# A change to a kernel

A Trainium2 kernel in Tile. Each change is traced through the code before it is run; then its result is given, and at the end why.

## The inputs

From the reference program:

~~~python
D_MODEL = 1024
BATCH = 1
SEQ = 1024
DEPTH = 2
N_EVEN = (DEPTH + 1) // 2
N_ODD = DEPTH // 2
CHUNK = 64
EPS = 1e-6
RET_HEADS = 4
RET_DV = D_MODEL // 2 // RET_HEADS
RET_DK = RET_DV
ROPE_BASE = 10000.0
GLA_HEADS = 4
GLA_DV = D_MODEL // 2 // GLA_HEADS
GLA_DK = GLA_DV // 2
GLA_RANK = 16
GLA_TAU = 16.0
AB_SIZES = (RET_HEADS * RET_DK, RET_HEADS * RET_DK, RET_HEADS * RET_DV, RET_HEADS * RET_DV,
            GLA_HEADS * GLA_DK, GLA_HEADS * GLA_DK, GLA_HEADS * GLA_DV, GLA_HEADS * GLA_DV,
            GLA_RANK)
AB_IN = sum(AB_SIZES)
HGRN_DK = 128
HGRN_HEADS = D_MODEL // HGRN_DK
HGRN_DV = D_MODEL // HGRN_HEADS
C_IN = 4 * D_MODEL
D_FF = ((8 * D_MODEL // 3 + 255) // 256) * 256
N_EXPERTS = 8
TOP_K = 2
EXPERT_FF = 7 * D_MODEL // 2
OUT_SCALE = (2 * DEPTH) ** -0.5
kernel_name = "hybrid_retnet_gla_hgrn2_moe_trunk"
_drawn_inputs = setup_inputs
def setup_inputs(seed: int = 0) -> dict:
    key = jax.random.key(seed)
    ks = jax.random.split(key, 24)
    f32 = jnp.float32
    def nrm(k, shape, scale):
        return jax.random.normal(k, shape, f32) * scale
    def gain(k, shape):
        return 1.0 + 0.02 * jax.random.normal(k, shape, f32)
    ds = D_MODEL ** -0.5
    return {
        "x": nrm(ks[0], (BATCH, SEQ, D_MODEL), 1.0),
        "positions": jnp.broadcast_to(jnp.arange(SEQ, dtype=jnp.int32), (BATCH, SEQ)),
        "norm_mix_g": gain(ks[1], (DEPTH, D_MODEL)),
        "norm_ffn_g": gain(ks[2], (DEPTH, D_MODEL)),
        "final_norm_g": gain(ks[3], (D_MODEL,)),
        "ab_w_in": nrm(ks[4], (N_EVEN, D_MODEL, AB_IN), ds),
        "gla_w_a2": nrm(ks[5], (N_EVEN, GLA_RANK, GLA_HEADS * GLA_DK), GLA_RANK ** -0.5),
        "gla_b_a2": nrm(ks[6], (N_EVEN, GLA_HEADS * GLA_DK), 0.1),
        "ret_norm_g": gain(ks[7], (N_EVEN, RET_DV)),
        "gla_norm_g": gain(ks[8], (N_EVEN, GLA_DV)),
        "ab_w_out": nrm(ks[9], (N_EVEN, D_MODEL, D_MODEL), ds * OUT_SCALE),
        "ffn_w_gate": nrm(ks[10], (N_EVEN, D_MODEL, D_FF), ds),
        "ffn_w_up": nrm(ks[11], (N_EVEN, D_MODEL, D_FF), ds),
        "ffn_w_down": nrm(ks[12], (N_EVEN, D_FF, D_MODEL), D_FF ** -0.5 * OUT_SCALE),
        "hgrn_lb_logits": nrm(ks[13], (DEPTH, HGRN_HEADS * HGRN_DK), 0.1),
        "c_w_in": nrm(ks[14], (N_ODD, D_MODEL, C_IN), ds),
        "hgrn_norm_g": gain(ks[15], (N_ODD, HGRN_DV)),
        "c_w_out": nrm(ks[16], (N_ODD, D_MODEL, D_MODEL), ds * OUT_SCALE),
        "moe_router": nrm(ks[17], (N_ODD, D_MODEL, N_EXPERTS), ds),
        "moe_w_gate": nrm(ks[18], (N_ODD, N_EXPERTS, D_MODEL, EXPERT_FF), ds),
        "moe_w_up": nrm(ks[19], (N_ODD, N_EXPERTS, D_MODEL, EXPERT_FF), ds),
        "moe_w_down": nrm(ks[20], (N_ODD, N_EXPERTS, EXPERT_FF, D_MODEL), EXPERT_FF ** -0.5 * OUT_SCALE),
    }
def setup_inputs(seed=0):
    import zlib
    import numpy as np
    out = dict(_drawn_inputs(seed))
    spreads = {}
    factors = {'norm_mix_g': 2.733,
     'final_norm_g': 8.992,
     'gla_b_a2': 3.401,
     'ret_norm_g': 22.076,
     'gla_norm_g': 22.535,
     'hgrn_lb_logits': 6.533,
     'hgrn_norm_g': 26.876,
     'norm_ffn_g': 8.0}
    for name, (base, spread) in spreads.items():
        noise = np.random.default_rng([zlib.crc32(name.encode()), seed]).standard_normal(out[name].shape)
        drawn = base * np.exp(spread * noise) if base else spread * noise
        out[name] = __import__('jax').numpy.asarray(drawn.astype(out[name].dtype))
    for name, factor in factors.items():
        out[name] = (out[name] * factor).astype(out[name].dtype)
    return out
~~~

## The kernel

This version passes the check below. Parts that the changes do not touch are left out, as marked.

~~~python
import math
from contextlib import ExitStack, contextmanager
import numpy as np
import concourse.bass as bass
import concourse.tile as tile
from concourse import mybir
from concourse.masks import make_identity
F32 = mybir.dt.float32
F32R = mybir.dt.float32r
I32 = mybir.dt.int32
U32 = mybir.dt.uint32
U8 = mybir.dt.uint8
AF = mybir.ActivationFunctionType
OP = mybir.AluOpType
PSUM = bass.MemoryType.PSUM
T = 1024
D = 1024
HT = 512
P = 128
KB = D // P
D_FF = 2816
E_FF = 3584
N_EXP = 8
CAP = 288
TR = 96
CAPS = (256, 288, 284, 280, 272, 264, 256, 256)
BASE = [sum(CAPS[:r]) for r in range(N_EXP + 1)]
N_MAIN = BASE[N_EXP]
MAX_MORE = 3
N_X = 7
N_ROWS = N_MAIN + N_X * CAP
I_MORE = N_EXP * CAP
I_SPARE = I_MORE + N_X * CAP
N_IDX = -(-(I_SPARE + 2 * T) // P) * P
TILES_SEEN = 6
EPS = 1e-6
LEVELS = (1, 2, 4, 8, 16, 32, 64)
BUFS = {"s": 2, "row": 2, "vg": 4, "xr": 3, "hn": 4, "mxl": 2}
C_DEC, C_QDEC, C_KDEC, C_INV, C_BEF, C_MASK = 0, 512, 1024, 1028, 1029, 1157
N_MASK = P + 64 * 7
def shape_constants():
# ... lines 42 to 51 left out
    qdec = np.tile(np.exp((j[None, :] + 1.0) * lg[:, None]).reshape(1, -1), (P, 1))
# ... lines 53 to 55 left out
    f32 = np.concatenate([(dec * sc).reshape(P, -1), qdec, kdec * sc,
                          np.tile(inv, 2)[:, None],
# ... lines 58 to 60 left out
class Trunk:
    def __init__(self, tc, ins, consts, scratch, out):
        self.tc, self.nc = tc, tc.nc
        self.i, self.c, self.s, self.out = ins, consts, scratch, out
        self.n = 0
        self.late = []
        self.hold = ()
    def nm(self, base):
        self.n += 1
        return f"{base}{self.n}"
    def pool(self, name, bufs=1, psum=False, **kw):
        kw |= dict(space=PSUM) if psum else {}
        return self.tc.tile_pool(name=self.nm(name), bufs=bufs, reuse_waits="tile", **kw)
    def t(self, pool, shape, tag, bufs=None, dt=F32):
        return pool.tile(shape, dt, name=self.nm(tag), tag=tag, bufs=bufs or BUFS.get(tag))
    def pj(self, shape):
        return self.t(self.pp, shape, "pj")
    def dn(self, shape):
        return self.t(self.pp, shape, "dn")
    def defer(self, ticks, f, *a):
        self.late.append([ticks, f, a])
    def tick(self):
        for e in self.late:
            e[0] -= 1
        go = [e for e in self.late if e[0] <= 0]
        self.late = [e for e in self.late if e[0] > 0]
        with self.tc.issue_after(self.last_mm.ins):
            for _, f, a in go:
                f(*a)
    def flush(self):
        while self.late:
            self.tick()
    def bcast_rows(self, ap, n, parts=P):
        return bass.AP(tensor=ap.tensor, offset=ap.offset, ap=[[0, parts], [1, n]])
    def unit(self, src, pool=None):
        nc = self.nc
        if pool is None:
            pool = self.wps[self.wn % len(self.wps)]
            self.wn += 1
        wp, nst, nhl = pool
        shape = [P, src.shape[1], src.shape[2]]
        st = self.t(wp if nst else self.wps[0][0], shape, "wst", nst or self.wps[0][1])
        nc.sync.dma_start(st, src)
        hi, lo = (self.t(wp, shape, t, nhl, F32R) for t in ("whi", "wlo"))
        with ExitStack() as behind:
            for ins in self.hold:
                behind.enter_context(self.tc.issue_after(ins.ins))
            act = nc.scalar.activation(hi, st, AF.Copy)
            dve = nc.vector.tensor_tensor(lo, st, hi.bitcast(F32), op=OP.subtract)
        self.mark = act, dve
        return hi, lo
    def piece(self, w, c0, n=256, rows=4):
        wv = w.rearrange("(k p) c -> p k c", p=P)
        return [self.unit(wv[:, k:k + rows, c0:c0 + n]) for k in range(0, KB, rows)]
    def mm3(self, ps, l, r, start, stop):
        mm = self.nc.tensor.matmul
        mm(ps, l[0], r[0], start=start, stop=False)
        mm(ps, l[0], r[1], start=False, stop=False)
        self.last_mm = mm(ps, l[1], r[0], start=False, stop=stop)
    def fm(self, pc, banks, xs):
        for u in range(2):
            for b in range(2):
                for n, x in enumerate(xs):
                    for k in range(4):
                        w = [a[:, k, b * P:(b + 1) * P] for a in pc[u]]
                        self.mm3(banks[b][n], w, [a[:, 4 * u + k, :] for a in x],
                                 u == 0 and k == 0, u == 1 and k == 3)
    def tm(self, ps, x, t, pc, order=None):
        rows = KB // len(pc)
        order = order or range(KB)
        for k in order:
            s = slice(t * P, (t + 1) * P)
            self.mm3(ps, [a[:, k, s] for a in x], [a[:, k % rows, :] for a in pc[k // rows]],
                     k == order[0], k == order[-1])
    def rstd(self, ss, n, parts=P):
        nc = self.nc
        r = self.t(self.cp, [P, 4], "rstd", 6)[:parts, :n]
        nc.gpsimd.tensor_scalar(r, ss, 1.0, EPS, op0=OP.mult, op1=OP.add)
        self.last_pow = nc.gpsimd.tensor_tensor(r, r, self.mhalf[:parts, :n], op=OP.pow)
        return r
    def norm_rows(self, pool, tag, h, gain, parts=P):
        nc = self.nc
        hn = self.t(pool, [P, D], tag)[:parts]
        ss = self.t(self.cp, [P, 1], "ss1", 4)[:parts]
        nc.scalar.activation(hn, h, AF.Square, scale=1.0 / 32.0, accum_out=ss)
        r = self.rstd(ss, 1, parts)
        nc.vector.scalar_tensor_tensor(hn, h, r, gain[:parts], op0=OP.mult, op1=OP.mult)
        return hn
    def rows_to_fm(self, ptile, rows, dst, t, blocks=((0, 4, 1.0), (4, 4, 1.0))):
        nc = self.nc
        for b, n, gain in blocks:
            ps = ptile([P, 4, P])[:, :n, :]
            for k in range(n):
                nc.tensor.transpose(ps[:, k, :], rows[:, (b + k) * P:(b + k + 1) * P], self.ident)
            hi, lo = (a[:, b:b + n, t * P:(t + 1) * P] for a in dst)
            nc.scalar.activation(hi, ps, AF.Copy, scale=gain)
            nc.vector.scalar_tensor_tensor(lo, ps, gain, hi.bitcast(F32), op0=OP.mult, op1=OP.subtract)
    def half(self):
        return tuple(self.t(self.hnp, [P, KB, HT], t, 2, F32R) for t in ("xhi", "xlo"))
    def gain_rows(self, pool, tag, ap):
        g = self.t(pool, [P, D], tag)
        self.nc.sync.dma_start(g, self.bcast_rows(ap, D))
        return g
    def build(self, upto=9):
        nc, tc = self.nc, self.tc
        with ExitStack() as ctx:
# ... lines 167 to 170 left out
            self.ident = cp.tile([P, P], F32, name="ident")
            make_identity(nc, self.ident)
            self.mhalf = cp.tile([P, 4], F32, name="mhalf")
# ... lines 174 to 193 left out
    def small_loads(self):
        nc, cp, i = self.nc, self.cp, self.i
        self.hgain = cp.tile([P, 3], F32, name="hgain")
        for n, k in enumerate(("ret_norm_g", "gla_norm_g", "hgrn_norm_g")):
            nc.sync.dma_start(self.hgain[:, n:n + 1], i[k].rearrange("o p -> p o"))
        self.lgt = cp.tile([P, 2, 8], F32, name="lgt")
        nc.sync.dma_start(self.lgt, i["hgrn_lb_logits"].rearrange("l (h p) -> p l h", p=P))
    def lower_bound(self):
        nc, cp, lgt = self.nc, self.cp, self.lgt
        m = cp.tile([P, 8], F32, name="lbm")
        nc.vector.tensor_tensor(m, lgt[:, 0], lgt[:, 1], op=OP.max)
        e = cp.tile([P, 2, 8], F32, name="lbe")
# ... lines 206 to 210 left out
        self.lb = cp.tile([P, 8], F32, name="lb")
        nc.vector.tensor_tensor(self.lb, e[:, 1], m, op=OP.mult)
        self.oml = cp.tile([P, 8], F32, name="oml")
        nc.vector.tensor_scalar(self.oml, self.lb, -1.0, 1.0, op0=OP.mult, op1=OP.add)
        self.omls = cp.tile([P, 8], F32, name="omls")
        nc.vector.tensor_scalar(self.omls, self.oml, P ** -0.5, None, op0=OP.mult)
    @contextmanager
    def mix_pool(self, layer):
        with self.pool("att") as self.ap:
            self.layer = layer
            self.mk = self.ap.tile([P, N_MASK], U8, name=f"mk{layer}")
            self.A = [self.ap.tile([P, 8, P], F32, name=f"A{layer}_{n}", tag=f"A{n}") for n in range(2)]
            yield
    def att_consts(self):
        nc = self.nc
        mf = self.t(self.ap, [P, N_MASK], "row", 1 + self.layer)
        nc.sync.dma_start(mf, self.c["f32"][:, C_MASK:])
        nc.gpsimd.tensor_copy(self.mk, mf)
        for a in self.A:
            nc.gpsimd.memset(a, 0.0)
    def qk(self):
        return self.t(self.ap, [P, T], "qk", (4, 5)[self.layer])
    def qq(self):
        return self.t(self.ap, [P, 2, T + T // 2], "qq", 2 - self.layer)
    def proj_fm(self, w, c0, x, evac):
        pc = self.piece(w, c0)
        banks = [[self.pj([P, HT]) for _ in range(2)] for _ in range(2)]
        self.fm(pc, banks, x)
        evac(banks)
    def proj_tm(self, w, c0, x, dst, func, pc=None):
        pc = pc or self.piece(w, c0)
        for t in range(8):
            ps = self.pj([P, 256])
            self.tm(ps, x[t // 4], t % 4, pc)
            self.nc.scalar.activation(dst[t // 4][:, t % 4, :], ps, func)
    def vg(self):
        return [self.t(self.ap, [P, 4, 256], "vg", 4) for _ in range(2)]
    def ck(self, t, c):
        return t[:, c * P:(c + 1) * P]
    def scores_gated(self, units):
        nc = self.nc
        def rows():
            for u in units:
                for Q, p0, p1, a in u["Q"]:
                    yield u, Q, p0, p1, self.A[a]
        def mask(a, n, shape):
            m = self.mk[:, a:a + n]
            return m[:, None, :].to_broadcast([P] + shape) if len(shape) == 2 else \
                m.rearrange("p (b i) -> p b i", i=shape[2])[:, None, :, :].to_broadcast([P] + shape)
        for u in units:
            u["t"], u["o"] = u["f"], 0
        for u, Q, p0, p1, _ in rows():
# ... lines 263 to 268 left out
        for u, Q, _, _, A in rows():
            for hb in range(2):
                ps = self.dn([P, 4, P])
                for c4 in range(4):
                    c = 4 * hb + c4
                    nc.tensor.matmul(ps[:, c4, :], self.ck(u["K"], c), self.ck(Q, c), start=True, stop=True)
                nc.vector.copy_predicated(A[:, 4 * hb:4 * hb + 4, :], mask(0, P, [4, P]), ps)
        for n, s in enumerate(LEVELS):
            nb = 64 // s
            M = P - s if s >= 32 else P
            m0 = P + 64 * n
            if n == 1:
                for u, Q, _, _, A in rows():
                    for hb in range(2):
                        ps = self.dn([P, 4, 2, 32, 2])
                        for c4 in range(4):
                            c = 4 * hb + c4
# ... lines 286 to 294 left out
            elif n:
                for u in units:
                    h = len(u["Q"])
                    for hb in range(h):
                        cs = range(8 // h * hb, 8 // h * (hb + 1))
                        ps = self.dn([P, len(cs), h, nb, s])
                        Qv = u["QQ"][:, :, :T].rearrange("p a (c b t i) -> p a c b t i", c=8, t=2, i=s)
                        for c in cs:
                            nc.tensor.matmul(ps[:M, c - cs[0]], u["K"][:, c * P:c * P + M], Qv[:, :, c, :, 1, :],
                                             start=True, stop=True)
                        for i, (_, _, _, a) in enumerate(u["Q"]):
                            Av = self.A[a].rearrange("p c (b t i) -> p c b t i", t=2, i=s)[:M, cs[0]:cs[-1] + 1, :, 1, :]
                            nc.vector.copy_predicated(Av, mask(m0, 64, [len(cs), nb, s])[:M], ps[:M, :, i])
            for u in units:
                blocks = T // (2 * s)
# ... lines 310 to 318 left out
                nc.vector.tensor_tensor(Kv, Kv, tv[:, :, 1:2].to_broadcast([P, blocks, s]), op=OP.mult)
                nt = u["f"][:, u["o"]:u["o"] + blocks] if n else u["T"]
                u["o"] += blocks if n else 0
                nc.vector.tensor_tensor(nt, tv[:, :, 0], tv[:, :, 1], op=OP.mult)
                u["t"] = nt
    def keys_to_rows(self, src, scale=1.0):
        nc = self.nc
        dst = self.t(self.ap, [P, 8, P], "kt", 1 + self.layer)
        for hb in range(2):
            ps = self.dn([P, 4, P])
            for c in range(4):
                nc.tensor.transpose(ps[:, c, :], self.ck(src, 4 * hb + c), self.ident)
            nc.scalar.activation(dst[:, 4 * hb:4 * hb + 4, :], ps, AF.Copy, scale=scale)
        return dst
    def state(self):
        return self.t(self.ap, [P, 8, P], "s", 2)
    def states(self, KT, V, vc, decay):
        nc = self.nc
        S = self.state()
        for cb in range(2):
            kv = self.dn([P, 4, P])
            for c4 in range(4 - cb):
                c = 4 * cb + c4
                nc.tensor.matmul(kv[:, c4], KT[:, c, :], V[cb][:, c4, vc], start=True, stop=True)
                if c == 0:
                    nc.vector.tensor_copy(S[:, 1, :], kv[:, 0])
                else:
                    nc.vector.scalar_tensor_tensor(S[:, c + 1, :], S[:, c, :], decay(c), kv[:, c4],
                                                   op0=OP.mult, op1=OP.add)
        return S
    def heads_out(self, heads, V, G, sink):
        nc, ap = self.nc, self.ap
        for hb in range(2):
            ost = self.t(ap, [P, 4, 256], "row", 1 + self.layer)
            for a, (A, inter) in enumerate(heads):
                vc = slice(P * a, P * a + P)
                ps = self.dn([P, 4, P])
                ss = self.t(self.cp, [P, 4], "ss4", 4)
                for c4 in range(4):
                    c = 4 * hb + c4
                    it = inter(c) if c else []
                    nc.tensor.matmul(ps[:, c4, :], A[:, c, :], V[hb][:, c4, vc], start=True, stop=not it)
                    for n, (l, r) in enumerate(it):
                        nc.tensor.matmul(ps[:, c4, :], l, r, start=False, stop=n == len(it) - 1)
                for c4 in range(4):
                    nc.scalar.activation(ost[:, c4, vc], ps[:, c4, :], AF.Square, scale=P ** -0.5,
                                         accum_out=ss[:, c4:c4 + 1])
                r = self.rstd(ss, 4)
                for c4 in range(4):
                    nc.vector.scalar_tensor_tensor(ost[:, c4, vc], ps[:, c4, :], r[:, c4:c4 + 1], G[hb][:, c4, vc],
                                                   op0=OP.mult, op1=OP.mult)
            sink(hb, ost)
    def to_dram(self, col):
        od = self.s["o"].rearrange("(t p) d -> p t d", p=P)
        def sink(hb, ost):
            self.nc.gpsimd.dma_start(od[:, 4 * hb:4 * hb + 4, col:col + 256], ost)
        return sink
    def o_halves(self, spans, blocks):
        oT = [self.half(), self.half()]
        for t in range(8):
            o = self.qk()
            for a, b in spans:
                self.nc.sync.dma_start(o[:, a:b], self.s["o"][t * P:(t + 1) * P, a:b])
            self.rows_to_fm(self.dn, o, oT[t // 4], t % 4, blocks)
        return oT
    def to_halves(self, oT, k0, gain):
        nc = self.nc
        def sink(hb, ost):
            for b in range(2):
                ps = self.dn([P, 4, P])
                for t in range(4):
                    nc.tensor.transpose(ps[:, t, :], ost[:, t, b * P:(b + 1) * P], self.ident)
                hi, lo = (a[:, k0 + b, :].rearrange("p (t i) -> p t i", t=4) for a in oT[hb])
                nc.scalar.activation(hi, ps, AF.Copy, scale=gain)
                nc.vector.scalar_tensor_tensor(lo, ps, gain, hi.bitcast(F32), op0=OP.mult, op1=OP.subtract)
        return sink
    def ab_consts(self):
        nc, ap, cp = self.nc, self.ap, self.cp
        cst = ap.tile([P, C_INV + 1], F32, name="rcst")
        nc.sync.dma_start(cst, self.c["f32"][:, :C_INV + 1])
        wa2 = cp.tile([16, 256], F32, name="wa2")
        nc.sync.dma_start(wa2, self.i["gla_w_a2"][0])
        ba2 = cp.tile([P, 2], F32, name="ba2")
        nc.sync.dma_start(ba2, self.i["gla_b_a2"].rearrange("o (b p) -> p (o b)", p=P))
        return cst, wa2, ba2
    def mix_ab(self, x):
        nc, tc, ap = self.nc, self.tc, self.ap
        w = self.i["ab_w_in"][0]
        for t in range(8):
# ... lines 408 to 413 left out
            hn = self.norm_rows(ap, "s", h, g)
            self.rows_to_fm(self.dn, hn, x[t // 4], t % 4)
        G = self.vg()
        bt = ap.tile([P, 8, 16], F32, name="bt")
# ... lines 418 to 431 left out
        for hf in range(2):
            ps = self.dn([P, 4, P])
            for t in range(4):
                nc.tensor.transpose(ps[:16, t, :], bt[:, 4 * hf + t, :], self.ident)
# ... lines 436 to 441 left out
        def ev_q(banks):
            for b in range(2):
                for hf in range(2):
                    for a in range(2):
                        r = slice(64 * a, 64 * a + 64)
                        nc.vector.tensor_copy(qs[b][r, a, hf * HT:(hf + 1) * HT], banks[b][hf][r])
        def ev_k(banks):
            for b in range(2):
                for hf in range(2):
                    nc.scalar.activation(ks[b][:, hf * HT:(hf + 1) * HT], banks[b][hf], AF.Copy, scale=64 ** -0.5)
# ... lines 452 to 454 left out
        with tc.manual_schedule(engines={mybir.EngineType.Activation}):
            for pr in (1, 0):
                fs[pr] = self.qk()
                for hf in range(2):
                    f = fs[pr][:, hf * HT:(hf + 1) * HT]
                    ps = self.dn([P, HT])
                    nc.tensor.matmul(ps, wa2[:, pr * P:(pr + 1) * P], ba[:16, hf * HT:(hf + 1) * HT], start=True, stop=True)
                    z = self.t(ap, [P, HT], "t2" if hf else "tt", 2)
                    nc.scalar.activation(z, ps, AF.Abs, bias=ba2[:, pr:pr + 1])
                    nc.vector.tensor_scalar(f, ps, ba2[:, pr:pr + 1], 0.0, op0=OP.add, op1=OP.min)
# ... lines 465 to 474 left out
        for pr in (1, 0):
            u = dict(QQ=qs[pr], Q=[(qs[pr][:, a], 64 * a, 64 * a + 64, a) for a in range(2)],
                     K=ks[pr], f=fs[pr], T=self.t(ap, [P, HT], "tt", 2))
            self.scores_gated([u])
            V = self.vg()
            self.proj_tm(w, 2560 + 256 * pr, x, V, AF.Copy)
            if pr == 0:
                G = self.vg()
                self.proj_tm(w, 3072, x, G, AF.Silu)
            KT = self.keys_to_rows(ks[pr])
            S = self.state()
            for c in range(7):
                kv = self.dn([P, 2, P])
                nc.tensor.matmul(kv, KT[:, c, :], V[c // 4][:, c % 4, :], start=True, stop=True)
                for a in range(2):
                    r = slice(64 * a, 64 * a + 64)
                    if c == 0:
                        nc.vector.tensor_copy(S[r, 1, :], kv[r, a, :])
                    else:
                        nc.vector.scalar_tensor_tensor(S[r, c + 1, :], S[r, c, :], u["t"][r, c:c + 1], kv[r, a, :],
                                                       op0=OP.mult, op1=OP.add)
# ... lines 496 to 499 left out
        for pr in range(2):
            Q, K = self.qq(), [self.qk() for _ in range(2)]
            Q = [Q[:, a, :T] for a in range(2)]
            for base, dst in ((0, Q), (512, K)):
                def ev(X, dst=dst):
                    for hf in range(2):
                        s = slice(hf * HT, (hf + 1) * HT)
                        for b in range(2):
                            t = self.t(ap, [P, HT], "t2", 2)
                            nc.vector.tensor_tensor(dst[b][:, s], X[b][hf], cos[:, s], op=OP.mult)
                            for a in range(2):
                                i, o = slice(64 * a, 64 * a + 64), slice(64 - 64 * a, 128 - 64 * a)
                                nc.vector.tensor_tensor(t[o], X[b][hf][i], sin[i, s], op=OP.mult)
                            nc.gpsimd.tensor_tensor(dst[b][:, s], dst[b][:, s], t, op=OP.add)
                self.proj_fm(w, base + 256 * pr, x, ev)
            for a in range(2):
                hd = 2 * pr + a
                for hb in range(2):
                    ps = self.dn([P, 4, P])
                    for c4 in range(4):
                        c = 4 * hb + c4
# ... lines 521 to 525 left out
            V, G = self.vg(), self.vg()
            self.proj_tm(w, 1024 + 256 * pr, x, V, AF.Copy)
            heads = []
            for a in range(2):
                hd = 2 * pr + a
                KT = self.keys_to_rows(K[a], kdec[:, hd:hd + 1])
                S = self.states(KT, V, slice(P * a, P * a + P), lambda c, hd=hd: self.c["cdec"][hd])
# ... lines 533 to 540 left out
    def rotary_tables(self, inv):
# ... lines 542 to 565 left out
        for off, dst, r in ((0.0, sin, r), (math.pi / 2, cos, nh)):
# ... lines 567 to 576 left out
            for hf in range(2):
                for a in range(2):
                    src = nl if a and not off else r
                    nc.sync.dma_start(dst[64 * a:64 * a + 64, hf * HT:(hf + 1) * HT], src[64 * hf:64 * hf + 64, :])
        return cos, sin
    def mix_c(self, x, pc):
# ... lines 583 to 585 left out
        for pr in range(4):
            def vgp(which, pc=None):
                t = self.vg()
                self.proj_tm(w, (2048, 3072)[which] + 256 * pr, x, t, (AF.Copy, AF.Silu)[which], pc)
                return t
            if pr == 0:
                V = vgp(0, pc)
                self.att_consts()
                G = vgp(1)
            QQ = self.qq()
            us = [dict(QQ=QQ[:, a:a + 1], Q=[(QQ[:, a], 0, P, a)], K=self.qk(), f=self.qk(),
                       T=self.t(ap, [P, HT], "tt", 2)) for a in range(2)]
            def ev_q(banks):
                for b in range(2):
                    for hf in range(2):
                        nc.scalar.activation(QQ[:, b, hf * HT:(hf + 1) * HT], banks[b][hf], AF.Silu)
            def ev_f(banks):
                for b in range(2):
                    h = 2 * pr + b
                    for hf in range(2):
                        f, k = (us[b][n][:, hf * HT:(hf + 1) * HT] for n in ("f", "K"))
                        nc.scalar.activation(f, banks[b][hf], AF.Sigmoid)
                        nc.scalar.activation(k, banks[b][hf], AF.Sigmoid, scale=-1.0)
                        nc.vector.tensor_scalar(f, f, self.oml[:, h:h + 1], self.lb[:, h:h + 1],
                                                op0=OP.mult, op1=OP.add)
                        nc.vector.tensor_scalar(k, k, self.omls[:, h:h + 1], None, op0=OP.mult)
# ... lines 612 to 614 left out
            if pr:
                V = vgp(0)
            heads = []
            for a in range(2):
                u = us[a]
                S = self.states(self.keys_to_rows(u["K"]), V, slice(P * a, P * a + P),
                                lambda c, u=u: u["t"][:, c:c + 1])
                heads.append((self.A[a], lambda c, u=u, S=S: [(self.ck(u["Q"][0][0], c), S[:, c, :])]))
            if pr:
                G = vgp(1)
# ... lines 625 to 629 left out
    def outproj(self, w, src, oT, w2, pairs, done):
        nc = self.nc
        wv = w.rearrange("(k p) c -> p k c", p=P)
        wu = [[None] * 4 for _ in range(2)]
        for i, k in enumerate(pairs):
            for n in range(2):
                wu[n][k] = self.unit(wv[:, 2 * k:2 * k + 2, n * HT:(n + 1) * HT], self.wps[0] if i < 2 else w2)
        order = [2 * k + b for k in pairs for b in range(2)]
        for t in range(8):
            h = self.t(self.op, [P, D], "h", 6)
            nc.sync.dma_start(h, src[t * P:(t + 1) * P, :])
            for n in range(2):
# ... lines 642 to 644 left out
                nc.vector.tensor_tensor(hc, hc, ps, op=OP.add)
            self.tick()
            self.defer(1, done, h, t)
    def outproj_ab(self, oT, w2):
        nc = self.nc
        g = self.gain_rows(self.op, "gain", self.i["norm_ffn_g"][0])
        x = [None, None]
        def place(hn, t):
            if t % 4 == 0:
                x[t // 4] = self.half()
            self.rows_to_fm(self.dn, hn, x[t // 4], t % 4)
        def done(h, t):
            nc.gpsimd.dma_start(self.s["h0"][t * P:(t + 1) * P, :], h)
            hn = self.norm_rows(self.op, "hn", h, g)
            self.defer(max(1, 4 * (t // 4) + 3 - t), place, hn, t)
        self.outproj(self.i["ab_w_out"][0], self.i["x"][0], oT, w2, (0, 2, 3, 1), done)
        self.flush()
        return x
    def outproj_c(self, oT, w2):
# ... lines 664 to 667 left out
        def done(h, t):
            nc.gpsimd.dma_start(self.s["h2"][t * P:(t + 1) * P, :], h)
            hn = self.norm_rows(self.op, "hn", h, g)
            nc.gpsimd.dma_start(self.s["hn2"][t * P:(t + 1) * P, :], hn)
            self.route(hn, t)
        self.outproj(self.i["c_w_out"][0], self.s["h1"], oT, w2, (0, 1, 2, 3), done)
        self.flush()
        self.route_end()
    def ffn(self, x):
        nc, i = self.nc, self.i
        wg, wu, wd = (i[k][0] for k in ("ffn_w_gate", "ffn_w_up", "ffn_w_down"))
        wd = wd.rearrange("(f p) c -> p f c", p=P)
        NF2 = D_FF // 256
        with self.pool("ffn") as fp:
            g = self.gain_rows(fp, "gain", i["norm_mix_g"][1])
            def finish(h, dst, t):
                hn = self.norm_rows(fp, "hn", h, g)
                self.rows_to_fm(self.dn, hn, dst, t)
            for hf in range(2):
                hid = []
                for f2 in range(NF2):
                    ht = self.t(fp, [P, 2, HT], "hid", NF2)
                    banks = []
                    for w in (wg, wu):
# ... lines 692 to 694 left out
                    for b in range(2):
                        nc.scalar.activation(ht[:, b, :], banks[0][b][0], AF.Silu)
                        nc.vector.tensor_tensor(ht[:, b, :], ht[:, b, :], banks[1][b][0], op=OP.mult)
                    hid.append(ht)
                    self.tick()
                x[hf] = self.half()
                hs = []
                for u in range(4):
# ... lines 703 to 705 left out
                    hs.append(h)
                acc = [(self.dn if n > 3 else self.pj)([P, HT]) for n in range(8)]
                for f2 in range(NF2):
                    hh, hl = (self.t(fp, [P, 2, HT], t, 2, F32R) for t in ("hh", "hl"))
                    nc.scalar.activation(hh, hid[f2], AF.Copy)
                    nc.vector.tensor_tensor(hl, hid[f2], hh.bitcast(F32), op=OP.subtract)
                    for b in range(2):
                        f = 2 * f2 + b
                        wt = self.unit(wd[:, f:f + 1, :])
                        for u in range(4):
                            for n in range(2):
                                self.mm3(acc[2 * u + n], [a[:, b, u * P:(u + 1) * P] for a in (hh, hl)],
                                         [a[:, 0, n * HT:(n + 1) * HT] for a in wt], f == 0, f == 2 * NF2 - 1)
                    self.tick()
                if hf:
                    pc = self.piece(i["c_w_in"][0], 2048)
                for u in range(4):
                    r0 = hf * HT + u * P
                    for n in range(2):
                        hc = hs[u][:, n * HT:(n + 1) * HT]
                        nc.vector.tensor_tensor(hc, hc, acc[2 * u + n], op=OP.add)
                    nc.gpsimd.dma_start(self.s["h1"][r0:r0 + P, :], hs[u])
                    self.defer(1 + u, finish, hs[u], x[hf], u)
            self.flush()
        return pc
    def router_setup(self):
        nc, cp = self.nc, self.rp
        r = self.r = {}
        r["w"] = cp.tile([P, KB, N_EXP], F32, name="wr")
        nc.gpsimd.dma_start(r["w"], self.i["moe_router"][0].rearrange("(k p) e -> p k e", p=P))
        r["before"] = cp.tile([P, P], F32, name="before")
        nc.gpsimd.dma_start(r["before"], self.c["f32"][:, C_BEF:C_BEF + P])
        r["ones"] = cp.tile([P, P], F32, name="ones")
        nc.vector.memset(r["ones"], 1.0)
        self.iota8 = cp.tile([P, N_EXP], F32, name="iota8")
        nc.gpsimd.iota(self.iota8, pattern=[[1, N_EXP]], base=0, channel_multiplier=0,
                       allow_small_or_imprecise_dtypes=True)
        self.tok = cp.tile([P, 8], I32, name="tok")
        nc.gpsimd.iota(self.tok, pattern=[[P, 8]], base=0, channel_multiplier=1)
        self.spare = cp.tile([P, 8, 2], F32, name="spare")
        nc.gpsimd.iota(self.spare, pattern=[[P, 8], [T, 2]], base=I_SPARE, channel_multiplier=1,
                       allow_small_or_imprecise_dtypes=True)
        r["cum"] = cp.tile([P, N_EXP], F32, name="cum")
        nc.vector.memset(r["cum"], 0.0)
        self.rows = cp.tile([P, 8, 2], I32, name="rows")
        self.pick = cp.tile([P, 3, 8, 2], F32, name="pick")
        z = cp.tile([P, N_IDX // P], I32, name="zidx")
# ... lines 753 to 755 left out
    def route(self, hn, t):
        nc, tc, r, cp = self.nc, self.tc, self.r, self.rp
        hT = self.t(self.op, [P, KB, P], "kt", 2)
        for b in range(2):
            ps = self.dn([P, 4, P])
            for k in range(4):
                nc.tensor.transpose(ps[:, k, :], hn[:, (4 * b + k) * P:(4 * b + k + 1) * P], self.ident)
            if b:
                nc.scalar.activation(hT[:, 4 * b:4 * b + 4, :], ps, AF.Copy)
            else:
                nc.vector.tensor_copy(hT[:, 4 * b:4 * b + 4, :], ps)
        ps = self.dn([P, 2, N_EXP])
        for k in range(KB):
            nc.tensor.matmul(ps[:, 0, :], hT[:, k, :], r["w"][:, k, :], start=k == 0, stop=k == KB - 1)
# ... lines 770 to 784 left out
        nc.tensor.matmul(ps[:, 1, :], r["before"], oh, start=True, stop=False)
        nc.tensor.matmul(ps[:, 1, :], r["ones"], r["cum"], start=False, stop=True)
        nc.vector.tensor_copy(pos, ps[:, 1, :])
        nc.vector.tensor_tensor(r["cum"], r["cum"], oh, op=OP.add)
        for n, o in enumerate((oh1, oh2)):
            nc.vector.scalar_tensor_tensor(jk, o, 1.0, pos, op0=OP.mult, op1=OP.mult, accum_out=pp[:, n:n + 1])
        nc.vector.scalar_tensor_tensor(sp, ef, float(CAP), pp, op0=OP.mult, op1=OP.add)
# ... lines 792 to 798 left out
    def unordered(self, ins, others, why):
        for o in others:
            self.tc.declare_no_dep(ins.ins, o.ins, reason=why)
        others.append(ins)
    def where(self, out, cond, a, b):
        nc = self.nc
        w = self.t(self.rp, [P] + list(b.shape)[1:], f"wh{len(b.shape)}", 2)[:b.shape[0]]
        nc.vector.tensor_tensor(w, a, b, op=OP.subtract)
        nc.vector.tensor_tensor(w, w, cond, op=OP.mult)
        return nc.vector.tensor_tensor(out, w, b, op=OP.add)
    def first_expert(self):
        nc, cp, r = self.nc, self.rp, self.r
        ps = self.dn([P, N_EXP])
        nc.tensor.matmul(ps, r["ones"], r["cum"], start=True, stop=True)
        s = cp.tile([P, 3, N_EXP], F32, name="few")
        key, mx, self.head = (s[:, n, :] for n in range(3))
        ix = cp.tile([P, N_EXP], U32, name="fewix")
# ... lines 816 to 818 left out
        self.order1 = cp.tile([1, 1], I32, name="order1")
# ... lines 820 to 823 left out
    def load_index(self, ap):
        return self.nc.values_load(ap, engines={mybir.EngineType.SP}, min_val=0, max_val=N_EXP - 1,
                                   skip_runtime_bounds_check_because=WHY)
    def rank(self):
        nc, cp, r = self.nc, self.rp, self.r
        ps = self.dn([P, N_EXP])
        nc.tensor.matmul(ps, r["ones"], r["cum"], start=True, stop=True)
        s = cp.tile([P, 7, N_EXP], F32, name="rank")
# ... lines 832 to 836 left out
        ix = cp.tile([P, N_EXP], U32, name="rankix")
        nc.vector.max_index(ix, srt, key)
        nc.vector.tensor_copy(order, ix)
        self.ordn = cp.tile([1, N_EXP], I32, name="ordn")
        nc.vector.tensor_copy(self.ordn, ix[0:1, :])
        nc.vector.tensor_scalar(srt[:, 0:1], srt[:, 0:1], HEAD, None, op0=OP.subtract)
        q = cp.tile([P, 4, 16], F32, name="q")
# ... lines 844 to 848 left out
        for n in range(1, N_EXP):
            nc.vector.tensor_scalar(w, ef, order[:, n:n + 1], float(n), op0=OP.is_equal, op1=OP.mult)
            nc.vector.tensor_tensor(rk, rk, w, op=OP.add)
        for n in range(N_EXP):
            nc.vector.tensor_scalar(w, rk, float(n), float(CAPS[n]), op0=OP.is_equal, op1=OP.mult)
            nc.vector.tensor_tensor(ca, ca, w, op=OP.add)
            if n:
                nc.vector.tensor_scalar(w, rk, n - 0.5, float(CAPS[n - 1]), op0=OP.is_ge, op1=OP.mult)
                nc.vector.tensor_tensor(ba, ba, w, op=OP.add)
        self.rk = rk
        self.over = cp.tile([P, 16], F32, name="over")
        nc.vector.tensor_tensor(self.over, pos, ca, op=OP.subtract)
        self.ov = cp.tile([P, 16], F32, name="ov")
        nc.vector.tensor_scalar(self.ov, self.over, 0.0, None, op0=OP.is_ge)
        nc.vector.tensor_tensor(ba, ba, pos, op=OP.add)
        nc.vector.scalar_tensor_tensor(self.rowf.rearrange("p t n -> p (t n)"), self.ov, float(N_MAIN), ba,
                                       op0=OP.mult, op1=OP.add)
        eg = cp.tile([P, 8, 4], F32, name="eg")
        nc.vector.tensor_copy(eg[:, :, 0:2], rk.rearrange("p (t n) -> p t n", n=2))
        nc.vector.tensor_copy(eg[:, :, 2:4], self.gate)
        nc.sync.dma_start(self.s["eg"].rearrange("(t p) n -> p t n", p=P), eg)
        nc.vector.memset(xt, 0.0)
        for m in range(MAX_MORE):
            for n in range(N_EXP):
                nc.vector.memset(th[:, n:n + 1], 8.0 * (CAPS[n] + m * CAP) + 0.5)
            nc.vector.tensor_tensor(th, srt, th, op=OP.is_ge)
            nc.vector.tensor_tensor(xt, xt, th, op=OP.add)
        nc.vector.memset(one, 1.0)
        nc.vector.tensor_tensor_scan(run, one, xt, 0.0, op0=OP.mult, op1=OP.add)
        self.xn = cp.tile([1, N_EXP], I32, name="xn")
        nc.vector.tensor_copy(self.xn, run[0:1, :])
    def route_end(self):
        nc, cp, r = self.nc, self.rp, self.r
        self.gate = cp.tile([P, 8, 2], F32, name="gate")
        e = cp.tile([P, 8, 3], F32, name="ge")
        for n in range(2):
            nc.vector.tensor_tensor(e[:, :, n], self.pick[:, 0, :, n], self.pick[:, 0, :, 0], op=OP.subtract)
        nc.scalar.activation(e[:, :, 0:2], e[:, :, 0:2], AF.Exp)
        nc.vector.tensor_tensor(e[:, :, 2], e[:, :, 0], e[:, :, 1], op=OP.add)
        nc.vector.reciprocal(e[:, :, 2], e[:, :, 2])
        for n in range(2):
            nc.vector.tensor_tensor(self.gate[:, :, n], e[:, :, n], e[:, :, 2], op=OP.mult)
        self.rowf = cp.tile([P, 8, 2], F32, name="rowf")
    def expert_weights(self, e):
        return [self.i[k][0, bass.ds(e, 1)].rearrange("o a b -> (o a) b")
                for k in ("moe_w_gate", "moe_w_up", "moe_w_down")]
    @contextmanager
    def expert_pool(self):
        with self.pool("mx") as self.mp, self.pool("w2") as w2:
            wps = self.wps
            self.wps = [wps[0], wps[0], (w2, 2, 2)]
            yield
            self.wps = wps
    def moe(self):
        nc, tc = self.nc, self.tc
        last = N_EXP - 1
        with self.expert_pool():
            e = self.e1
            x = self.tokens(e * CAP, CAPS[0])
            self.defer(2, self.rank)
            for r in range(N_EXP):
                w = self.expert_weights(e)
                if r == last:
                    self.precombine_later(BASE[last])
                hid = self.gate_up(x, w)
                ix = x[2]
                if r < last:
                    e = self.load_index(self.ordn[0:1, r + 1:r + 2])
                    x = self.tokens(e * CAP, CAPS[r + 1])
                    self.down(hid, w, self.store_rows(BASE[r]))
                else:
                    self.down(hid, w, self.last_rows(ix, last), now=True)
        nx = nc.values_load(self.xn[0:1, 7:8], min_val=0, max_val=N_X, skip_runtime_bounds_check_because=WHY)
        with tc.If(nx > 0):
            with self.expert_pool():
                self.further_tiles(nx)
            self.combine()
    def whole_expert(self, idx0, row0, cap, e):
        w = self.expert_weights(e)
        x = self.tokens(idx0, cap)
        self.down(self.gate_up(x, w), w, self.store_rows(row0), now=True)
    def tokens(self, idx0, cap):
        nc, mp = self.nc, self.mp
        xh, xl = (self.t(mp, [P, KB, CAP], t, 2, F32R)[:, :, :cap] for t in ("mxh", "mxl"))
        tr = P if cap <= 2 * P else TR
        cuts = [(a, min(tr, cap - a)) for a in range(0, cap, tr)]
        nr = len(cuts)
        ix = self.t(mp, [P, 3], "ix", 2, I32)
        nc.sync.dma_start(ix[:tr, :nr], self.s["idx"][bass.ds(idx0, nr * tr), :].rearrange("(j p) o -> p (j o)", p=tr))
        ixs = []
        for j, (a, n) in enumerate(cuts):
            ixs.append((a, n, ix[:n, j:j + 1]))
            xr = self.t(mp, [P, D], "xr", 3)[:n, :]
            nc.gpsimd.indirect_dma_start(out=xr, out_offset=None, in_=self.s["hn2"],
                                         in_offset=bass.IndirectOffsetOnAxis(ap=ix[:n, j:j + 1], axis=0))
            for b in range(2):
                ps = self.pj([P, 4, P])[:, :, :n]
                for k in range(4):
                    nc.tensor.transpose(ps[:, k, :], xr[:, (4 * b + k) * P:(4 * b + k + 1) * P], self.ident[:n, :n])
                hi = xh[:, 4 * b:4 * b + 4, a:a + n]
                nc.scalar.activation(hi, ps, AF.Copy)
                nc.vector.tensor_tensor(xl[:, 4 * b:4 * b + 4, a:a + n], ps, hi.bitcast(F32), op=OP.subtract)
        return xh, xl, ixs
    def gate_up(self, x, w):
        nc, mp = self.nc, self.mp
        NF = E_FF // P
        cap = x[0].shape[2]
        hh, hl = (self.t(mp, [P, NF, CAP], t, 1, F32R)[:, :, :cap] for t in ("mhh", "mhl"))
        for f2 in range(NF // 2):
            banks = []
            for wm in w[:2]:
                bk = [[self.pj([P, CAP])[:, :cap]] for _ in range(2)]
                self.fm(self.piece(wm, 256 * f2), bk, [x[:2]])
                banks.append(bk)
            for b in range(2):
                f = 2 * f2 + b
                t = self.t(mp, [P, CAP], "sl", 3)[:, :cap]
                nc.scalar.activation(t, banks[0][b][0], AF.Silu)
                nc.vector.tensor_tensor(t, t, banks[1][b][0], op=OP.mult)
                act = nc.scalar.activation(hh[:, f, :], t, AF.Copy)
                dve = nc.vector.tensor_tensor(hl[:, f, :], t, hh[:, f, :].bitcast(F32), op=OP.subtract)
            self.mark = act, dve
            self.tick()
        return hh, hl, x[2]
    def down(self, hid, w, sink, now=False):
        nc, mp = self.nc, self.mp
        NF = E_FF // P
        cap = hid[0].shape[2]
        cuts = [c[:2] for c in hid[2]]
        wd = w[2].rearrange("(f p) c -> p f c", p=P)
        def rows(ch, yT):
            for j, (a, n) in enumerate(cuts):
                ps = self.pj([P, 4, P])[:n]
                for d in range(4):
                    nc.tensor.transpose(ps[:, d, :], yT[:, d, a:a + n], self.ident)
                sink(ch, j, a, n, ps.rearrange("p d c -> p (d c)"))
        copies = ()
        for ch in range(2):
            acc = [self.dn([P, CAP])[:, :cap] for _ in range(4)]
            for fg in range(NF // 2):
                self.hold = copies if fg else ()
                wt = self.unit(wd[:, 2 * fg:2 * fg + 2, ch * HT:(ch + 1) * HT])
                self.hold = ()
                for b in range(2):
                    f = 2 * fg + b
                    for d in range(4):
                        self.mm3(acc[d], [a[:, b, d * P:(d + 1) * P] for a in wt], [a[:, f, :] for a in hid[:2]],
                                 f == 0, f == NF - 1)
                self.tick()
            yT = self.t(mp, [P, 4, CAP], "yT", 2)[:, :, :cap]
            copies = [nc.scalar.activation(yT[:, d, :], acc[d], AF.Copy) if d % 2 else
                      nc.vector.tensor_copy(yT[:, d, :], acc[d]) for d in range(4)]
            if now and ch:
                rows(ch, yT)
            else:
                self.defer(2, rows, ch, yT)
        if now:
            self.flush()
    def store_rows(self, row0):
        def sink(ch, j, a, n, ps):
            nc = self.nc
            y = self.t(self.mp, [P, HT], "y", 3)[:n, :]
            nc.scalar.activation(y, ps, AF.Copy)
            nc.gpsimd.dma_start(self.s["ys"][bass.ds(row0 + a, n), ch * HT:(ch + 1) * HT], y)
        return sink
    def precombine_later(self, bound):
        nc, mp, cp = self.nc, self.mp, self.rp
        self.fgain = self.gain_rows(mp, "gain", self.i["final_norm_g"])
        rf = self.rowf
        m, gm = (cp.tile([P, 8, 2], F32, name=n) for n in ("rowm", "gatem"))
        rc = cp.tile([P, 8, 2], I32, name="rowc")
        nc.vector.tensor_scalar(m, rf, float(bound), None, op0=OP.is_lt)
        nc.vector.tensor_tensor(gm, self.gate, m, op=OP.mult)
        nc.vector.tensor_scalar(rc, rf, float(bound - 1), None, op0=OP.min)
        def load(t):
            a = self.t(mp, [P, KB * CAP], "mxh", 2)
            b = self.t(mp, [P, KB * CAP], "mxl", 2)
            h, ys, o = a[:, :D], (a[:, D:2 * D], b[:, :D]), b[:, D:2 * D]
            nc.sync.dma_start(h, self.s["h2"][t * P:(t + 1) * P, :])
            for n in range(2):
                nc.gpsimd.indirect_dma_start(out=ys[n], out_offset=None, in_=self.s["ys"][:bound, :],
                                             in_offset=bass.IndirectOffsetOnAxis(ap=rc[:, t, n:n + 1], axis=0))
            self.defer(1 if t < 5 else 5, add, t, h, ys, o)
        def add(t, h, ys, o):
            act, dve = self.mark
            with self.tc.issue_after(dve.ins), self.tc.issue_after(act.ins):
                for n in range(2):
                    nc.vector.scalar_tensor_tensor(h, ys[n], gm[:, t, n:n + 1], h, op0=OP.mult, op1=OP.add)
                nc.gpsimd.dma_start(self.s["acc"][t * P:(t + 1) * P, :], h)
                ss = self.t(cp, [P, 1], "ss1", 4)
                nc.scalar.activation(o, h, AF.Square, scale=1.0 / 32.0, accum_out=ss)
                nc.vector.scalar_tensor_tensor(o, h, self.rstd(ss, 1), self.fgain, op0=OP.mult, op1=OP.mult)
            nc.gpsimd.dma_start(self.out[0, t * P:(t + 1) * P, :], o)
        for t, n in enumerate((3, 5, 7, 9, 11, 13, 18, 25)):
            self.defer(n, load, t)
    def last_rows(self, ixs, e):
        nc, mp, cp = self.nc, self.mp, self.rp
        acc, gs, dst, sums, done = [], [], [], [], []
        out = self.out[0]
        slot = cp.tile([P, 3], F32, name="slot")
        nc.gpsimd.iota(slot, pattern=[[8 * ixs[0][1], 3]], base=0, channel_multiplier=8,
                       allow_small_or_imprecise_dtypes=True)
        def add(ch, j, n, ps):
            a = acc[j][:, ch * HT:(ch + 1) * HT]
            o = self.t(mp, [P, HT], "y", 3)[:n, :]
            nc.vector.scalar_tensor_tensor(a, ps, gs[j], a, op0=OP.mult, op1=OP.add)
            nc.scalar.activation(o, a, AF.Square, scale=1.0 / 32.0, accum_out=sums[j][:, ch:ch + 1])
            return a
        def sink(ch, j, _, rows, ps):
            gain = self.fgain[:rows, ch * HT:(ch + 1) * HT]
            if ch == 0:
                a = self.t(mp, [P, D], "xr", 3)[:rows, :]
                off = bass.IndirectOffsetOnAxis(ap=ixs[j][2], axis=0)
                nc.gpsimd.indirect_dma_start(out=a, out_offset=None, in_=self.s["acc"], in_offset=off)
                eg = self.t(cp, [P, 4], "egr", 3)[:rows, :]
                nc.gpsimd.indirect_dma_start(out=eg, out_offset=None, in_=self.s["eg"], in_offset=off)
                g = self.t(cp, [P, 4], "gr", 3)[:rows, :]
                for n in range(2):
                    nc.vector.scalar_tensor_tensor(g[:, n:n + 1], eg[:, n:n + 1], float(e), eg[:, 2 + n:3 + n],
                                                   op0=OP.is_equal, op1=OP.mult)
                nc.vector.tensor_tensor(g[:, 2:3], g[:, 0:1], g[:, 1:2], op=OP.add)
                nc.vector.tensor_tensor(g[:, 3:4], slot[:rows, j:j + 1], self.srt[:rows, e:e + 1], op=OP.is_ge)
                d = self.t(cp, [P, 1], "dst", 3, I32)[:rows, :]
                nc.vector.tensor_copy(g[:, 0:1], ixs[j][2])
                nc.vector.scalar_tensor_tensor(d, g[:, 3:4], 4.0 * T, g[:, 0:1], op0=OP.mult, op1=OP.add)
                acc.append(a)
                gs.append(g[:, 2:3])
                dst.append(d)
                sums.append(self.t(cp, [P, 3], "sums", 3)[:rows, :])
                a = add(ch, j, rows, ps)
                nc.vector.tensor_tensor(a, a, gain, op=OP.mult)
                return
            a = add(ch, j, rows, ps)
            ss = sums[j]
            nc.gpsimd.tensor_tensor(ss[:, 2:3], ss[:, 0:1], ss[:, 1:2], op=OP.add)
            r = self.rstd(ss[:, 2:3], 1, rows)
            nc.scalar.activation(acc[j][:, :HT], acc[j][:, :HT], AF.Copy, scale=r)
            nc.vector.scalar_tensor_tensor(a, a, r, gain, op0=OP.mult, op1=OP.mult)
            st = nc.gpsimd.indirect_dma_start(
                out=out, out_offset=bass.IndirectOffsetOnAxis(ap=dst[j][:, :1], axis=0), in_=acc[j], in_offset=None,
                bounds_check=T - 1, oob_is_err=False)
            self.unordered(st, done, "a token has one row in an expert")
        return sink
    def further_tiles(self, nx):
        nc, tc = self.nc, self.tc
        last = N_EXP - 1
        e = self.load_index(self.ordn[0:1, last:last + 1])
        self.whole_expert(e * CAP, BASE[last], CAPS[last], e)
        with self.pool("ft") as fp:
            base = fp.tile([P, N_EXP], F32, name="xbase")
            nc.vector.tensor_tensor(base, self.run, self.xt, op=OP.subtract)
            rowx, w = (fp.tile([P, 16], F32, name=n) for n in ("rowx", "xw"))
            nc.vector.memset(rowx, 0.0)
            for n in range(N_EXP):
                nc.vector.tensor_scalar(w, self.rk, float(n), base[:, n:n + 1], op0=OP.is_equal, op1=OP.mult)
                nc.vector.tensor_tensor(rowx, rowx, w, op=OP.add)
            nc.vector.scalar_tensor_tensor(rowx, rowx, float(CAP), self.over, op0=OP.mult, op1=OP.add)
            nc.vector.tensor_scalar(w, rowx, float(N_MAIN), None, op0=OP.add)
            rows = self.rows.rearrange("p t n -> p (t n)")
            self.where(rows, self.ov, w, self.rowf.rearrange("p t n -> p (t n)"))
            nc.vector.tensor_scalar(w, rowx, float(I_MORE), None, op0=OP.add)
            dst = fp.tile([P, 16], I32, name="xdst")
# ... lines 1111 to 1118 left out
            z = fp.tile([P, HT], F32, name="zrow")
# ... lines 1120 to 1124 left out
            s = fp.tile([1, 3, N_EXP], F32, name="xef")
# ... lines 1126 to 1133 left out
            xe = fp.tile([1, 8], I32, name="xe")
# ... lines 1135 to 1154 left out
WHY = "made on the chip from counts of at most 1024 tokens"
HEAD = 65536.0
SCRATCH = {"o": ([T, D], F32), "h0": ([T, D], F32), "h1": ([T, D], F32), "h2": ([T, D], F32), "hn2": ([T, D], F32),
           "acc": ([T, D], F32), "eg": ([T, 4], F32), "idx": ([N_IDX, 1], I32), "ys": ([N_ROWS, D], F32)}
_INS = ['x', 'positions', 'norm_mix_g', 'norm_ffn_g', 'final_norm_g', 'ab_w_in', 'gla_w_a2', 'gla_b_a2', 'ret_norm_g',
        'gla_norm_g', 'ab_w_out', 'ffn_w_gate', 'ffn_w_up', 'ffn_w_down', 'hgrn_lb_logits', 'c_w_in', 'hgrn_norm_g',
        'c_w_out', 'moe_router', 'moe_w_gate', 'moe_w_up', 'moe_w_down']
def kernel(**inputs):
# ... lines 1163 to 1167 left out
    for name, a in [(n, np.ascontiguousarray(inputs[n])) for n in _INS] + [("f32c", f32c)]:
        arrays[f"in_{name}_dram"] = a
        ins[name] = nc.dram_tensor(f"in_{name}_dram", a.shape, mybir.dt.from_np(a.dtype), kind="ExternalInput").ap()
    scratch = {n: nc.dram_tensor(f"scr_{n}", s, d, kind="Internal").ap() for n, (s, d) in SCRATCH.items()}
    out = nc.dram_tensor("out_0_dram", [1, T, D], F32, kind="ExternalOutput").ap()
# ... lines 1173 to 1177 left out
~~~

## The check

Each version is built for the chip and then run in the instruction-level simulator with its race detector on. The run must end, and the outputs must be finite and agree with the reference within bounds. A version can fail by a data race, a semaphore race, a deadlock, NaN or inf, wrong values, a read of memory that it has not written, or a refusal by the build. The simulator fills memory that was never written with NaN and refuses most reads of bytes that still belong to an earlier tile. Tile gives a tile its slot at its first write; tiles of one tag take their slots in the order in which the code first writes them, while other ready work may be reordered; a deadlock over slots is found when the kernel is built.

## Change 1, to the kernel above

~~~diff
--- before.py
+++ after.py
@@ -976,6 +976,22 @@
         cap = hid[0].shape[2]
         cuts = [c[:2] for c in hid[2]]
         wd = w[2].rearrange("(f p) c -> p f c", p=P)
+        if len(cuts) <= 2:
+            for ch in range(2):
+                acc = [self.dn([P, HT])[:n] for _, n in cuts]
+                for fg in range(NF // 2):
+                    wt = self.unit(wd[:, 2 * fg:2 * fg + 2, ch * HT:(ch + 1) * HT])
+                    for b in range(2):
+                        f = 2 * fg + b
+                        for j, (a, n) in enumerate(cuts):
+                            self.mm3(acc[j], [x[:, f, a:a + n] for x in hid[:2]], [x[:, b, :] for x in wt],
+                                     f == 0, f == NF - 1)
+                    self.tick()
+                for j, (a, n) in enumerate(cuts):
+                    sink(ch, j, a, n, acc[j])
+            if now:
+                self.flush()
+            return
         def rows(ch, yT):
             for j, (a, n) in enumerate(cuts):
                 ps = self.pj([P, 4, P])[:n]
~~~

### Trace

**Step 1, the diff.** There is one hunk, in `down`, placed after `wd` is formed. For `len(cuts) <= 2` it takes a new path:
- Two `dn` tiles `[P, HT]` per `ch`. Stationary operand: `hh`/`hl` slices `[:, f, a:a+n]`. Moving operand: the weight pair `[:, b, :]`.
- One `unit` and one `tick` per `fg`.
- `sink(ch, j, a, n, acc[j])` called directly after each `ch` loop, then `flush` if `now`, then return.
- Not used on this path: `yT`, the `pj` transposes, `copies`/`hold`, and `self.defer(2, rows, ch, yT)`.

**Step 2, which calls take the path.** `tokens` has `tr = P if cap <= 2 * P else TR`. Cap 256 gives cuts (0,128), (128,128). Caps 288, 284, 280, 272 and 264 use `TR = 96`, which gives three cuts (264: 96, 96, 72). With `CAPS = (256, 288, 284, 280, 272, 264, 256, 256)`, ranks 0, 6 and 7 take the new path. So does `whole_expert` with `CAPS[last]`, inside the `If`. Rank 7 uses `last_rows` as its sink; ranks 0 and 6 use `store_rows`.

**Step 3, are the matmuls legal and right?** For j=0, f=0 the stationary operand is `hh[:, 0, 0:128]`, F32R `[128,128]`. The moving operand is `whi[:, 0, :]`, F32R `[128,512]`. The output is `[128,512]` fp32, which is 2048 bytes, exactly one bank. The product is tokens by features, summed over the 128 feature partitions of block f. The three products of `mm3` are hi·hi, hi·lo and lo·hi, the same set with the roles exchanged. `start` is true at f=0 and `stop` at f=27 (`NF = 3584/128 = 28`). The `start` of j=1 clears written-bits of a whole bank, but j=0 sits in another tile and so in another bank. The sums are right.

**Step 4, PSUM slots.** Does `dn` have room? `ffn` holds four `pj` and four `dn` accumulators of `[P, HT]` at once, so `dn` has at least four slots of that size. The new path holds two, then two more for `ch` 1. The deferred `rank` of rank 0 runs at tick 2 of `gate_up`, where it takes and releases one. No slot cycle appears.

**Step 5, the sink's operands.** `store_rows` reads `ps` as `[n, 512]` with ScalarE into `y`, the same shape that `ps.rearrange("p d c -> p (d c)")` gave. `ch * HT` still names the columns, because the weight slice was `ch*HT:(ch+1)*HT`. In `last_rows`, VectorE takes `ps` from PSUM and `a` from SBUF, which is one PSUM tensor input. The Trainium skill's page on PSUM allows at most one such input, so this is legal. Tag `xr` gives two tiles out of three slots and `y` has three. Both fit.

**Step 6, hold and mark.** The old code set `self.hold` only to queue weight splits behind the `yT` copies. There is no `yT` here, and `hold` stays `()`. `unit` still writes `self.mark`, which the precombine's `add` reads. `self.last_mm` is set by `mm3` before each `tick`. These close.

**Step 7, ranks 0 and 6.** Their rows of `ys` used to be stored two ticks later and are now stored sooner in program order. After rank 6, `precombine_later(BASE[last])` first loads at tick 3, and its gather reads `ys[:bound]`. Both halves of rank 6 are already written in program order. Rank 5 has three cuts, and its deferred rows of `ch` 1 run at tick 2 of rank 6's `gate_up`. The input of the precombine is complete.

**Step 8, rank 7: is `acc` in DRAM complete when its sink gathers it?** The sink at `ch == 0` issues an indirect gather with `in_=self.s["acc"]` through the expert's token indices. In the printed code the only writer of `scr_acc` is `add(t, ...)` in the precombine. Ticks are counted from `precombine_later`, called just before rank 7's `gate_up`:
- `load(t)` runs at ticks 3, 5, 7, 9, 11, 13, 18, 25.
- `add` follows by `self.defer(1 if t < 5 else 5, ...)`: 4, 6, 8, 10, 12, then t=5 at 13+5 = 18, t=6 at 18+5 = 23, t=7 at 25+5 = 30.

Does a defer made inside a tick lose one count in that same tick? `tick` decrements and rebuilds `self.late` before calling `f`, so an entry appended by `load` is first decremented at the next tick. Thirty stands.

`gate_up` has `NF // 2 = 14` ticks (1 to 14). `down` at `ch` 0 has 14 more (15 to 28). In the old code, `rows` for `ch` 0 was deferred by 2 after tick 28 and so ran at tick 30. It stood behind `add(7)` in `self.late`, because `add(7)` was appended at tick 25. The order was `add(7)`, then the gather, with no slack.

In the new code, `sink(0, 0, ...)` and `sink(0, 1, ...)` run straight after tick 28. `add(7)` is emitted at tick 30, after the second `fg` of `ch` 1. The gathers therefore precede the write of `scr_acc[896:1024]` in program order.

**Step 9, does the scheduler repair it?** Tile derives dependencies from the traced order. The gather comes before the write, so the later DMA write becomes a write-after-read that waits for the gather. This is no race; it fixes the wrong order. Rows 0 to 895 were traced earlier (`add(6)` at tick 23) and are sound.

**Step 10, are rows 896 to 1023 gathered?** The inputs are random and 2048 assignments spread over eight experts. The least-loaded expert still has many tokens, and about an eighth of them fall in the last 128 positions. Those rows of `scr_acc` were never written: the `SCRATCH` tensor is `kind="Internal"`, and no printed line fills it. Parts of `build` are left out, but no printed line suggests an earlier fill. The gather copies NaN into `a`.

**Step 11, where it goes.** `scalar_tensor_tensor(a, ps, gs[j], a)` adds to NaN. The `Square` with `accum_out` makes the row's sum NaN, and `rstd` makes the scale NaN. At `ch` 1 the scatter writes whole rows to `out` through `dst[j]`, after `add(7)` had stored valid rows there. The output rows for those tokens become NaN. The gather lands in a tile that it writes itself and its indices are in range, so no stale-tile or bounds refusal precedes this.

**Step 12, weighing.** Shapes, banks, slots and arithmetic close. The removed two-tick delay was what placed the gather behind `add(7)`, and the fault holds on every schedule. Unwritten DRAM shows as NaN by the simulator's fill. A report as an unwritten read is the nearest alternative. The forecast is failure with NaN.

Verdict before the run: it produces NaN or inf (chance of passing: 4 in 100).

### Result

The version produced NaN or inf.

~~~text
NonfiniteError: scr_acc has 40960 nan elements, 31.25% of the runs that the gather moves
~~~

## Trying a fix

Step 8 found it: rank 7's direct `ch == 0` sinks trace their gathers after tick 28, ahead of `add(7)` at tick 30. In `scr_acc`, 40960 NaN elements are 40 rows of 1024, and 31.25% of a 128-row gather. Restoring the two-tick delay for `ch == 0` supplies the missing order.

~~~diff
--- before.py
+++ after.py
@@ -989,5 +989,8 @@
                     self.tick()
                 for j, (a, n) in enumerate(cuts):
-                    sink(ch, j, a, n, acc[j])
+                    if ch:
+                        sink(ch, j, a, n, acc[j])
+                    else:
+                        self.defer(2, sink, ch, j, a, n, acc[j])
             if now:
                 self.flush()
~~~

Both `ch == 0` sinks now run at tick 30 behind `add(7)`, which entered `self.late` at tick 25, so the gathers depend on complete writes of `scr_acc`. The two first accumulators stay live into `ch` 1, which takes two more: four `dn` tiles, a number that `ffn` already holds. No `dn` user runs in those two ticks. The `ch` 1 sinks still follow, so `acc`, `gs` and `dst` are filled. A hidden second fault is the remaining risk. Chance of passing: 91 in 100.

The patched version passed the check.

The run confirms that the order of `add(7)` and rank 7's gathers was the whole failure, and that four live `dn` tiles fit; the patched version was not run on a chip. It cures the fault. It gives up the immediate sinks of `ch` 0, for `store_rows` too, which did not need the delay, and keeps two accumulators for two ticks of `ch` 1. The order still rests on the tie at tick 30.

## Why change 1 failed

Work traced before `add(7)` cannot receive its rows. The rule comes from the code: `add` is the only printed writer of `scr_acc`, and Tile takes dependencies from the traced order. Before the change, the two-tick deferral of `rows` and the list order of `self.late` put the gather behind that store.

A chip would be harmed too: the gather would take whatever DRAM held before instead of the partial sums (not run).

The trace in hindsight. The forecast was right. Step 8 decided it, with its tick count and the tie inside `self.late`; step 9 rightly added that Tile would keep the wrong order. Steps 10 and 11 followed the NaN to `out`, but the message already stops at the gather. Step 10 noted that `build` is partly left out; the result settles that nothing had filled the rows in question. Its "about an eighth" was an estimate for all tokens of the expert, while the message counts one gather and does not say which cut it served. The pass of the patched version supports steps 3 to 5 on the operand swap, the banks and the slots.

To carry over. When a change removes, shortens or lengthens a deferral, count the ticks of every other writer of what the moved code reads, and of every other user of what it writes, including ties within one tick. Tile orders accesses as they are traced and cannot restore a producer traced later.
